# A change to a kernel

A Trainium2 kernel in raw Bass. Each change is traced through the code before it is run; then its result is given, and at the end why.

## The inputs

From the reference program:

~~~python
D_MODEL = 1024
BATCH = 1
SEQ = 512
DEPTH = 1
MEM_LEN = 256
N_HEADS_MLA = 8
QK_NOPE_DIM = 64
QK_ROPE_DIM = 32
QK_HEAD_DIM = QK_NOPE_DIM + QK_ROPE_DIM
V_HEAD_DIM = 64
Q_LORA_RANK = 3 * D_MODEL // 8
KV_LORA_RANK = D_MODEL // 4
MLA_WIDTH = N_HEADS_MLA * V_HEAD_DIM
CONV_WIDTH = D_MODEL // 2
CONV_K = 3
N_HEADS_MEM = 4
MEM_HEAD_DIM = 128
MEM_WIDTH = N_HEADS_MEM * MEM_HEAD_DIM
N_BRANCH = 3
ROPE_BASE = 10000.0
Q_BLOCK = 128
EPS = 1e-6
IN_SIZES = (Q_LORA_RANK, KV_LORA_RANK, QK_ROPE_DIM,
            CONV_WIDTH, CONV_WIDTH, CONV_WIDTH,
            MEM_WIDTH,
            MLA_WIDTH, CONV_WIDTH, MEM_WIDTH,
            N_BRANCH * D_MODEL)
IN_WIDTH = sum(IN_SIZES)
HEAD_DIM = 64
N_FOX_HEADS = 8
N_DIL_HEADS = 8
FOX_WIDTH = N_FOX_HEADS * HEAD_DIM
DIL_WIDTH = N_DIL_HEADS * HEAD_DIM
MIX_WIDTH = FOX_WIDTH + DIL_WIDTH
IN_WIDTH_2 = 3 * FOX_WIDTH + N_FOX_HEADS + 3 * DIL_WIDTH
DILATION_PATTERNS = ((128, 1), (512, 4), (2048, 16))
RMS_EPS = 1e-6
def setup_inputs(seed=0):
    out = dict(first_inputs(seed))
    for name, value in second_inputs(seed + 1).items():
        if name != "x":
            out[name + "_2"] = value
    return out
def setup_inputs(seed=0):
    import zlib
    import numpy as np
    out = dict(_drawn_inputs(seed))
    spreads = {}
    factors = {'q_norm_g': 5.464,
     'kv_norm_g': 4.503,
     'q_head_g': 5.471,
     'k_head_g': 5.435,
     'mem_norm_g': 4.305,
     'mem_q_g': 5.167,
     'mem_k_g': 5.284,
     'conv_b': 3.089,
     'norm1_g_2': 4.041,
     'b_forget_2': 50.408,
     'norm2_g_2': 2.898}
    for name, (base, spread) in spreads.items():
        noise = np.random.default_rng([zlib.crc32(name.encode()), seed]).standard_normal(out[name].shape)
        drawn = base * np.exp(spread * noise) if base else spread * noise
        out[name] = __import__('jax').numpy.asarray(drawn.astype(out[name].dtype))
    for name, factor in factors.items():
        out[name] = (out[name] * factor).astype(out[name].dtype)
    return out
~~~

## The kernel

This version passes the check below. Parts that the changes do not touch are left out, as marked.

~~~python
from contextlib import ExitStack
import numpy as np
import concourse.bass as bass
from concourse import mybir
F32 = mybir.dt.float32
F32R = mybir.dt.float32r
BF16 = mybir.dt.bfloat16
U32 = mybir.dt.uint32
I32 = mybir.dt.int32
ALU = mybir.AluOpType
ACT = mybir.ActivationFunctionType
AX = mybir.AxisListType
# ... lines 13 to 15 left out
T = 512
TB = T // P
MEM = 256
MB = MEM // P
HEADS = 8
QL, KVL = 3, 2
# ... lines 22 to 24 left out
DH = 64
MEM_HEADS = 4
EPS = 1e-6
ATT2 = 16
# ... lines 29 to 64 left out
STEPS = []
# ... lines 66 to 68 left out
def build_schedule():
# ... lines 70 to 133 left out
    L = load("uv", 0, KVL * 512)
    for tb in range(TB):
        proj("uv", tb, [L])
# ... lines 137 to 145 left out
    def mem_values():
        STEPS.append(("sq", f"mk{MEM_HEADS - 1}"))
        Ls = [load("mv", c, 1024) for c in range(4)]
        for tb in range(MB):
# ... lines 150 to 166 left out
    def rows(a):
        for qb in range(TB):
            STEPS.append(("S", a, qb))
            if qb:
                STEPS.append(("W", a, qb - 1))
    def columns(a, kb):
        STEPS.append(("X", a, kb))
        STEPS.append(("L", a, kb))
# ... lines 175 to 181 left out
    STEPS.append(("W", 0, TB - 1))
    for h in range(HEADS):
        nxt = prep_mla(h + 1) if h + 1 < HEADS else iter(())
# ... lines 185 to 195 left out
        STEPS.append(("PV", h, 0))
# ... lines 197 to 199 left out
        STEPS.append(("PV", h, 1))
        more()
        if h + 1 < HEADS:
# ... lines 203 to 208 left out
        STEPS.append(("PV", h, 2))
        STEPS.append(("PV", h, 3))
        if h + 1 < HEADS:
            filler()
        rows(h + 1)
        STEPS.append(("O", h))
        if h + 1 < HEADS:
            filler()
            filler()
            STEPS.append(("W", h + 1, TB - 1))
# ... lines 219 to 222 left out
    for h in range(MEM_HEADS):
        a = HEADS + h
        filler()
        filler()
        STEPS.append(("W", a, TB - 1))
        for kb in range(MB):
            columns(a, kb)
        if h + 1 < MEM_HEADS:
            rows(a + 1)
        for kb in range(MB):
            STEPS.append(("PV", a, kb))
        STEPS.append(("O", a))
# ... lines 235 to 241 left out
    filler()
    STEPS.append(("split", "b", 8, 12))
    while fill:
        filler()
    for j in range(3 * KD):
        STEPS.append(("sigmoid", j))
        post("rb", j, [tile("br", j, 4, P, True)])
        if j >= 3 and j % 3 == 0:
            STEPS.append(("split", "y", j // 3 - 1, j // 3))
    STEPS.append(("split", "y", KD - 1, KD))
    for f in range(KD):
        post("res", f, [tile("wo", f, KD, P, True)])
        STEPS.append(("square", "x2", f))
        if 0 < f < KD - 1:
            STEPS.append(("sum", "x2", f))
    STEPS.append(("norm", "x2"))
    STEPS.append(("high_h", "x2"))
    forget = len(PROJ) + 1
    part(forget, 0, 2)
    tile("v2", 0, 2, T)
    post("forget", 0, [tile("wf", 0, KD, 8, True)])
    for i in range(1, 8):
        tile("v2", i, 2, T)
    STEPS.append(("key_biases",))
    def qk2(p, s):
        tile("qk2", 2 * p + s, KD, P)
    qk2(0, 0)
    qk2(0, 1)
    rows(12)
    qk2(1, 0)
    STEPS.append(("W", 12, TB - 1))
    qk2(1, 1)
    def out_part(f, k0, k1):
        if k0 == 0:
            load("wo2", f, KD * P)
            PROJ.append(("wo2", f, [len(LOADS) - 1]))
            TEMPS[len(PROJ) - 1] = len(TEMPS)
# ... lines 279 to 284 stand in the diff
        for i in range(TB):
# ... lines 286 to 296 stand in the diff
            out_part(0, 0, 3)
        elif j == 14:
            out_part(1, 0, 3)
# ... lines 300 to 307 stand in the diff
            STEPS.append(("split", "o", *{12: (0, 3), 13: (3, 6), 15: (6, KD)}[j]))
    for f in range(KD):
        if f in first_parts:
            STEPS.append(("proj", first_parts[f]))
            post("res2", f, [first_parts[f]])
        else:
            post("res2", f, [tile("wo2", f, KD, P, True)])
        STEPS.append(("square", "h2", f))
        if 0 < f < KD - 1:
            STEPS.append(("sum", "h2", f))
    STEPS.append(("norm", "h2"))
    STEPS.append(("high_h", "h2"))
    side_by_side("wq")
    part(len(PROJ), 0, 4)
    STEPS.append(("keys", 0))
    for i in range(2, 2 * PEER_HEADS):
        if i > 2:
            tile("wq", i, KD, P)
        STEPS.append(("keys", i - 1))
        if i == 2:
            tile("wq", i, KD, P)
    STEPS.append(("keys", 2 * PEER_HEADS - 1))
SPLIT = ("lat", "kpe", "conv", "gate", "qm", "r", "br", "wo", "wf", "v2", "qk2", "wo2", "wq")
PHASES = (("x", KD), ("b", 12), ("y", KD), ("x2", KD), ("o", KD), ("h2", KD))
def norm_shape(key):
    if key in ("x", "x2", "h2"):
        return KD, D, T
    if key == "mem":
        return KD, D, MEM
    if key == "ql":
        return QL, QL * P, T
    if key == "kvl":
        return KVL, KVL * P, T
    if key.startswith("mq"):
        return 1, P, T
    if key.startswith("mk"):
        return 1, P, MEM
    return 1, QKD, T
def program(nc, t_in, out):
    build_schedule()
    ctx = ExitStack()
    with ctx:
        def sem(name):
            return ctx.enter_context(nc.semaphore(name))
        LOW = 2 * KD * T + NKEEP + NCOLS + NCOLS % 2 + 640 + 24 + 3 * T + 2 + 2 * T
        HH = LOW + 16384
        SB = HH + 12288 + 24 * T
# ... lines 355 to 359 left out
        blocks = place("blocks", LOW, [SB - LOW], F32)
# ... lines 361 to 363 left out
        def region(off, n, k=None, of=None):
            at, base = of or ((low, 0) if off < LOW else (blocks, LOW))
            v = at[:, off - base:off - base + n]
            return v if k is None else v.rearrange("p (k n) -> p k n", k=k)
# ... lines 368 to 374 left out
        msf = region(o, 64).bitcast(BF16)
        msd = region(o + 64, 256).bitcast(BF16)
        cnt = region(o + 320, 256).bitcast(BF16)
        idb = region(o + 576, 64).bitcast(BF16)
        o += 640
        nmx, rsum, rinv = region(o, 8), region(o + 8, 8), region(o + 16, 8)
        o += 24
        lists_off = o
        lists = region(o, 3 * T, 3)
        expert_no = [region(o + 2 * P * tb, P).bitcast(U32) for tb in range(TB)]
        expert_gate = [region(o + 2 * P * tb + P, P) for tb in range(TB)]
        expert_lists = region(o, 2 * P * TB, TB)
        row_no = expert_no[DENSE]
        row_gate = expert_gate[DENSE]
        hidden_no = region(o + 2 * P * TB, P).bitcast(U32)
        o += 3 * T + 2
        spare_off = o
        o += 2 * T
        assert o == LOW
        NW = 5
        ring = region(o, NW * 1024, NW)
        o += NW * 1024
        NE = 5
        ebuf = region(o, NE * T, NE)
        o += NE * T
        NQ = 3
        sq = region(o, NQ * T, NQ)
        o += NQ * T
        rs = region(o, T)
        o += T
        dtmp = region(o, T)
        o += T
        PT_off = o
        o += 4 * T
        mkT_off = o
        mkT = region(o, 4 * MEM, 4)
        o += 4 * MEM
# ... lines 412 to 417 stand in the diff
        qm1 = region(o + 3 * T, 2 * T, 2)
        mv_off = o + 3 * T
        o += 5 * T
        assert o <= HH
        o = HH + 12288
        oT = region(o, 12 * T, 12)
        oT_off = o
        memT = region(o + 8 * T, KD * MEM, KD)
        o += 12 * T
        R1 = o
        lat = region(o, 6 * T, 6)
        o += 6 * T
        km1_off = o
        km1 = region(o, 2 * T, 2)
        o += 2 * T
        mq = region(o, 4 * T, 4)
        K2 = region(o, 4 * T, 4)
        o += 4 * T
        zsm = lists
        memgate = lat[:, 0:4, :]
        cwork = zsm
        zc = region(lists_off + 2 * T, T + 2)
        assert o <= SB, o
        yT = region(R1, 4096, KD)
        def rt(off, n, k=None):
            return region(TAIL + off, n, k, (tail, TAIL))
        UR = rt(0, 4 * 1024, 4)
        AF = rt(12288, 4 * T, 4)
        pq = AF
        GR = rt(14336, 4 * TD, 4)
        sk = rt(8192, 2048, 16)
        cand = rt(14336, 1024)
        eq = rt(15360, 1024)
        sc = staged[:, 8192:8192 + 2 * PEER_HEADS * T].rearrange("p (i t) -> p i t", i=2 * PEER_HEADS)
        tva = rt(16384, 1024, 4).rearrange("p t (h k) -> p t h k", h=16)
        tia = rt(17408, 1024, 4).rearrange("p t (h k) -> p t h k", h=16).bitcast(U32)
        tif = rt(18432, 128)
        cs = rt(18560, 64, 4)
        ci = rt(18624, 64, 4).bitcast(U32)
        ca = rt(18688, 64).bitcast(U32)
        cbf = rt(18752, 128, 2)
        sel = rt(18880, 128, 2)
        ee = rt(19008, 512, 8)
        es = rt(19520, 16)
        assert TAIL + 19856 <= SB
        zeros = region(HH + 6144, 4 * TD)
        on_chip = staged[:, :].rearrange("p (e t) -> p e t", e=NL)
        VR = UR
        picked = rt(19856, P)
        rated = rt(19984, P)
        token = rt(20112, 4)
        gf = staged[:, 0:D]
        fss = staged[:, D:D + 16]
        fsq = staged[:, 2 * D:2 * D + 8 * T].rearrange("p (u n) -> p u n", u=8)
        U4 = place("u_tiles_split", TAIL + 4096, [4, 2, KD, P], F32R)
        U2 = place("u_split", TAIL + 4096, [2, 2, KD, P], F32R)
        U2_third = place("u_split_third", TAIL + 10240, [2, KD, P], F32R)
        V2 = [place("v_split0", TAIL + 4096, [2, 2, D], F32R), place("v_split1", HH, [2, 2, D], F32R)]
        A2 = place("a_split", TAIL + 16384, [4, 2, TD], F32R)
        rows_in = region(4096, 4 * D, 4)
        VA = region(HH + 4096, TB * T).rearrange("p (t h d) -> p t h d", t=TB, h=HEADS)
# ... lines 479 to 484 stand in the diff
        NR = 8
        rgate = region(4096, NR * T, NR)
        yl = place("y_low", R1, [KD, T], F32R)
        ol = place("o_low", oT_off, [12, T], F32R)
        oh = (place("o_high", HH + 4096, [8, T], F32R), place("o_high_mem", PT_off, [4, T], F32R))
        craw = region(oT_off, NCONST - NKEEP)
        pos_i = ebuf[:, 0, :].bitcast(I32)
        ident = const[:, CN["ident"]:CN["ident"] + P]
        ones = const[:, CN["ones"]:CN["ones"] + P]
        rot = const[:, CN["rot"]:CN["rot"] + P]
        iota = const[:, CN["iota"]:CN["iota"] + P]
        iota16 = const[:, CN["iota16"]:CN["iota16"] + 16]
        def col(name, i=0, p0=0, p1=P):
            return cols[p0:p1, COLS[name] + i:COLS[name] + i + 1]
        bank = [ctx.enter_context(nc.psum_tensor(f"bank{i}", [P, T], F32)) for i in range(8)]
        pj = [bank[0], bank[1]]
        ax = [bank[2], bank[7]]
        scb = [bank[3], bank[4], bank[5]]
        scb2 = [bank[3], bank[4], bank[5], bank[2], bank[7]]
        ob = bank[6]
        kept = nc.dram_tensor("kept_hidden", (NS, P, TD), F32, kind="Internal").ap()
        raw_r = nc.dram_tensor("branch_gates", (3 * KD, P, T), F32, kind="Internal").ap()
        last_hidden = nc.dram_tensor("hidden_of_last_block", (NT, P, P), F32, kind="Internal").ap()
        gates = nc.dram_tensor("gates", (NKEYS, P, TD), F32, kind="Internal").ap()
        s_x = [sem(f"x_tiles_{c}_loaded") for c in range(4)]
        s_par = sem("params_loaded")
        s_const = sem("constants_loaded")
        s_raw = sem("masks_loaded")
        s_mem = sem("mem_loaded")
        s_pos = sem("positions_loaded")
        s_cast = sem("masks_cast")
        s_init = sem("buffers_set")
        s_zset = sem("zeros_set")
        s_init2 = sem("second_block_buffers_set")
        s_w = [sem(f"weights_in_slot{i}") for i in range(NW)]
        s_proj = sem("projections_done")
# ... lines 521 to 549 left out
        s_Ph = sem("probability_high_parts")
        s_ct = sem("counts_transposed")
        s_PV = sem("value_products_done")
        s_O = sem("head_outputs_done")
# ... lines 554 to 622 left out
        tiles = [s for s in STEPS if s[0] in ("S", "X")]
# ... lines 624 to 631 left out
        tile_bank = {s: ring_of(i)[1] for i, s in enumerate(tiles)}
        tile_before = {s: ring_of(i)[0] for i, s in enumerate(tiles)}
        s_no = {s[1:]: i + 1 for i, s in enumerate(x for x in tiles if x[0] == "S")}
        x_no = {s[1:]: i + 1 for i, s in enumerate(x for x in tiles if x[0] == "X")}
        w_no = {s[1:]: i + 1 for i, s in enumerate(x for x in STEPS if x[0] == "W")}
        pv_no = {s[1:]: i + 1 for i, s in enumerate(x for x in STEPS if x[0] == "PV")}
        arrives, n = [], [0] * NW
        for L, (kind, _, _) in enumerate(LOADS):
            n[L % NW] += 48 if kind == "uq" else 16
            arrives.append(n[L % NW])
        O_no = {s[1]: i + 1 for i, s in enumerate(x for x in STEPS if x[0] == "O")}
        post_no = {s[1:3]: s[4] for s in STEPS if s[0] == "post"}
        last_use = {}
        for n, (_, _, loads) in enumerate(PROJ):
            for L in loads:
                last_use[L] = n
# ... lines 648 to 690 left out
        def n_keys(a):
            return MB if HEADS <= a < 12 else TB
        def q0(a, kb):
            return kb * P if a >= 12 else 0
# ... lines 695 to 708 left out
        def _(sp):
# ... lines 710 to 714 left out
            def weights(L):
                kind, i, n = LOADS[L]
                if L >= NW:
                    was, c, _ = LOADS[L - NW]
                    if was == "mv" and c < 3:
                        sp.wait_ge(s_chunk, c + 1)
                    else:
                        sp.wait_ge(s_proj, last_use[L - NW] + 1)
                if kind == "uq":
                    w = ring[:, L % NW, 0:n].rearrange("p (k m) -> p k m", m=P)
                    rows = t_in[kind][i].rearrange("p (k m) -> p k m", m=QKD)
                    for m0, m1, c in ((0, 0, QKD), (QKD, NOPE + HALF, HALF), (QKD + HALF, NOPE, HALF)):
                        sp.dma_start(w[:, :, m0:m0 + c], rows[:, :, m1:m1 + c]).then_inc(s_w[L % NW], 16)
                    return
                sp.dma_start(ring[:, L % NW, 0:n], t_in[kind][i]).then_inc(s_w[L % NW], 16)
# ... lines 730 to 745 left out
            r_load = {L: i for L, (kind, i, _) in enumerate(LOADS) if kind == "r"}
            first_br = next(L for L, (kind, _, _) in enumerate(LOADS) if kind == "br")
            sp.wait_ge(s_zset, 1)
            for L in range(len(LOADS)):
                weights(L)
                if L - NW in r_load:
                    keep_r(r_load[L - NW])
                if 0 <= L - first_br - 2 < 3 * KD:
                    r_back(L - first_br - 2)
                if NW <= L < NW + NKEYS // 4:
                    zero_gates(L - NW)
                if L == NW - 1:
# ... lines 758 to 765 left out
                if LOADS[L][:2] == ("wq", 3):
# ... lines 767 to 836 left out
        def _(pool):
# ... lines 838 to 858 left out
            def second_block_buffers(lows):
                pool.wait_ge(s_wlo, lows)
                buffers_set[0] = 1
                pool.wait_ge(s_O, 12)
# ... lines 863 to 875 left out
            for s in STEPS:
# ... lines 877 to 901 left out
                elif s[0] == "X" and 12 <= s[1] < 24 and s[2] == TB - 1:
# ... lines 903 to 937 left out
        def _(pe):
            mm = nc.tensor.matmul
# ... lines 940 to 943 left out
            def proj(n, part=None):
# ... lines 945 to 955 left out
                else:
                    for L in loads:
                        pe.wait_ge(s_w[L % NW], arrives[L])
                ps = pj[n % 2]
                w = ring[:, loads[0] % NW, :]
                def run(nk, m, rhs, N=T):
                    for k in range(k_begin, min(k_end, nk)):
                        last = mm(ps[0:m, 0:N], w[:, k * m:(k + 1) * m], rhs(k),
                                  start=(k == 0), stop=(k == nk - 1))
                    return last
                def split(m, nk=KD):
# ... lines 967 to 970 left out
                    for k in range(k_begin, min(k_end, nk)):
# ... lines 972 to 975 left out
                        for j, (part, x) in enumerate(((0, high), (0, x_low[:, t, :]), (1, high))):
                            last = mm(ps[0:m, :], flat(u, part)[:, k * m:(k + 1) * m], x,
                                      start=(k == 0 and j == 0), stop=(k == nk - 1 and j == 2))
                    return last
                def values():
                    u = unit[n]
                    c = i % 4
                    if i == 0:
                        pe.wait_ge(s_Ph, x_no[(HEADS + MEM_HEADS - 1, MB - 1)])
                        pe.wait_ge(s_O, O_no[HEADS + MEM_HEADS - 1])
                    for tb in range(TB):
# ... lines 987 to 991 left out
                        for k in range(2):
# ... lines 993 to 995 left out
                            for j, (part, x) in enumerate(((0, hh), (0, hl), (1, hh))):
                                last = mm(bank[3 + tb][:, :], x[:, t, tb * P:(tb + 1) * P],
# ... lines 998 to 1002 left out
                def tok(lhs, nk, chunk):
                    for k in range(nk):
                        L = loads[k // chunk]
                        last = mm(ps[:, :], lhs(k), ring[:, L % NW, (k % chunk) * T:(k % chunk + 1) * T],
                                  start=(k == 0), stop=(k == nk - 1))
                        if kind == "mv" and i == MB - 1 and k % chunk == chunk - 1 and k < nk - 1:
# ... lines 1009 to 1031 left out
            def sum_squares(key, k):
                nk, width, N = norm_shape(key)
# ... lines 1034 to 1038 left out
                mm(ax[i % 2][0:rows, 0:N], ones[0:rows, 0:rows], sq[0:rows, j % NQ, 0:N],
                   start=(k == 0), stop=(k == nk - 1)).then_inc(s_squsd if k < nk - 1 else s_aux, 1)
# ... lines 1041 to 1044 left out
            def norm(key):
                nk = norm_shape(key)[0]
                if key == "mem":
                    i = auxi[("norm", key)]
                    need_aux(i)
                    pe.wait_ge(s_msq, 2 * nk - 1)
                    mm(ax[i % 2][:, 0:MEM], ones, dtmp[:, 0:MEM], start=True, stop=True).then_inc(s_aux, 1)
                    return
                if key in sums:
                    i, j = auxi[("norm", key)], sq0[key] + nk - 1
                    need_aux(i)
                    pe.wait_ge(s_sum, sums[key] + nk - 2)
                    mm(ax[i % 2][:, :], ones, rs, start=True, stop=False)
                    if key == "h2":
                        pe.wait_ge(s_post, post_no[("res2", 3)])
                        pe.wait_ge(s_O, O_no[12 + ATT2 - 1])
                        rows_transposed(0, 0, bank[3]).then_inc(s_hx0, 1)
                    pe.wait_ge(s_sq, j + 1)
                    mm(ax[i % 2][:, :], ones, sq[:, j % NQ, :], start=False, stop=True).then_inc(s_aux, 1)
# ... lines 1064 to 1067 left out
                for k in range(nk):
                    sum_squares(key, k)
            def rope():
# ... lines 1071 to 1073 left out
                mm(ax[i % 2][0:QKD, :], rot[0:QKD, 0:QKD], lat[0:QKD, 5, :], start=True, stop=True).then_inc(s_aux, 1)
            def operands(a):
                if a < HEADS:
                    return qm1[:, a % 2, :], km1[:, a % 2, :], QKD
                if a < 12:
                    return mq[:, a - HEADS, :], mkT[:, a - HEADS, :], P
                return Q2[:, (a - 12) % 4, :], K2[:, (a - 12) % 4, :], NOPE + 1
            def score_bank(step):
                if tile_before[step] >= 0:
                    was = tiles[tile_before[step]]
                    if was[0] == "S":
                        pe.wait_ge(s_E, s_no[was[1:]])
                    else:
                        pe.wait_ge(s_Ph, x_no[was[1:]])
                return tile_bank[step]
            def S(a, qb):
                q, k, K = operands(a)
                if qb == 0:
                    if a < HEADS:
                        pe.wait_ge(s_norm, norm_no[f"k{a}"])
                    elif a < 12:
                        pe.wait_ge(s_norm, norm_no[f"mk{a - HEADS}"])
                    else:
                        p = (a - 12) // 2
                        pe.wait_ge(s_cast, 4)
                        pe.wait_ge(s_init2, 1)
                        pe.wait_ge(s_evac, ev(pi[("qk2", 2 * p + 1)]))
                        pe.wait_ge(s_kb[(a - 12) % 4], 16 * ((a - 12) // 4 + 1))
                ps = score_bank(("S", a, qb))
                N = (qb + 1) * P if a >= 12 else n_keys(a) * P
                last = mm(ps[:, 0:N], q[0:K, qb * P:(qb + 1) * P], k[0:K, 0:N], start=True, stop=(a < 12))
                if 12 <= a < 20:
                    last = mm(ps[:, qb * P:N], idb, msf, start=False, stop=True)
                elif a >= 20:
                    last = mm(ps[:, 0:N], idb, msd[:, T - N:T], start=False, stop=True)
                last.then_inc(s_S, 1)
            def X(a, kb):
                if kb == 0:
                    pe.wait_ge(s_W, w_no[(a, TB - 1)])
                ps = score_bank(("X", a, kb))
                for qb in range(q0(a, kb) // P, TB):
                    last = nc.tensor.transpose(ps[:, qb * P:(qb + 1) * P], Pb[qb][:, kb * P:(kb + 1) * P], ident)
# ... lines 1116 to 1132 stand in the diff
                c = CN["cnt"] - NKEEP
                for m in range(4):
                    last = nc.tensor.transpose(ob[:, (3 - m) * P:(4 - m) * P], craw[:, c + m * P:c + (m + 1) * P],
                                               ident)
                last.then_inc(s_ct, 1)
            pe.wait_ge(s_const, 16)
            for s in STEPS:
                if s[0] == "proj":
                    proj(s[1])
                elif s[0] == "part":
                    proj(s[1], s[2:])
                elif s[0] == "norm":
                    norm(s[1])
                elif s[0] == "rope":
                    rope()
                elif s[0] == "S":
                    S(s[1], s[2])
                elif s[0] == "cast":
                    counts()
                elif s[0] == "X":
                    X(s[1], s[2])
                elif s[0] == "PV":
                    PV(s[1], s[2])
                elif s[0] == "keys":
                    i = s[1]
                    if i == 0:
                        pe.wait_ge(s_sk, 16)
                    if i == 2 * PEER_HEADS - 1:
                        for tb in range(2):
                            rows_transposed(1, tb, bank[ROW_BANKS[tb]])
                    pe.wait_ge(s_evac, ev(pi[("wq", i)]))
                    if i >= 4:
                        pe.wait_ge(s_qe, i - 3)
                    else:
                        pe.wait_ge(s_hxc, i + 1)
                    for tb in range(TB):
                        last = mm(bank[3 + i % 4][:, tb * P:(tb + 1) * P], pq[:, i % 4, tb * P:(tb + 1) * P],
# ... lines 1170 to 1176 left out
            def hidden(e, slot):
                pe.wait_ge(s_ulo, e + 1)
                at_least(pe, s_gelu, e - 1)
                for k in range(KD):
                    for w, x in ((0, hh), (0, hl), (1, hh)):
                        last = mm(bank[slot % 2][:, :], U4[:, slot, w, k, :], x[:, k, :],
                                  start=(k == 0 and x is hh and w == 0), stop=(k == KD - 1 and w == 1))
                last.then_inc(s_hid, 1)
            def outputs(j, slot, first=False):
                pe.wait_ge(s_vlo, j + 1)
                pe.wait_ge(s_alo, j + 1)
                for tb in range(DENSE):
                    for wa, wv in ((0, 0), (0, 1), (1, 0)):
                        for dh in range(2):
                            done = mm(bank[2 + 2 * tb + dh][:, :], A2[:, slot, wa, tb * P:(tb + 1) * P],
# ... lines 1192 to 1194 left out
            def last_outputs(j, slot):
                pe.wait_ge(s_vlo, j + 1)
                pe.wait_ge(s_alo, j + 1)
                for tb in range(DENSE):
                    for dh in range(2):
                        for wa, wv in ((0, 0), (0, 1), (1, 0)):
                            done = mm(bank[2 + 2 * tb + dh][:, :], A2[:, slot, wa, tb * P:(tb + 1) * P],
# ... lines 1202 to 1214 left out
        def _(act):
# ... lines 1216 to 1231 left out
            def cast():
              act.wait_ge(s_raw, 16)
              act.wait_ge(s_const, 16)
              for dst, name, n in ((msf, "msf", 128), (msd, "msd", 512)):
                c = CN[name] - NKEEP
                nc.scalar.copy(dst, craw[:, c:c + n]).then_inc(s_cast, 1)
              act.wait_ge(s_ct, 1)
              nc.scalar.copy(cnt, ob[:, :]).then_inc(s_cast, 1)
              nc.scalar.copy(idb, ident).then_inc(s_cast, 1)
            def evac(n):
                kind, i, _ = PROJ[n]
                if kind == "v2":
                    if i % 4 == 3:
                        V = (VA, VB)[i // 4]
                        for tb in range(TB):
# ... lines 1247 to 1250 left out
                            nc.scalar.copy(V[:, tb], bank[3 + tb][:, :].rearrange("p (h d) -> p h d", h=HEADS))\
# ... lines 1252 to 1255 left out
                if n in TEMPS:
# ... lines 1257 to 1268 left out
                    else:
                        nc.scalar.copy(dst, ps[:, :]).then_inc(s_evac, 1)
                elif kind == "lat":
                    nc.scalar.copy(lat[:, i, :], ps[:, :]).then_inc(s_evac, 1)
                elif kind == "kpe":
                    nc.scalar.copy(lat[0:QKD, 5, :], ps[0:QKD, :]).then_inc(s_rc, 1)
                    chain[0] += 1
                    act.wait_ge(s_rc, chain[0])
                    nc.scalar.copy(lat[0:ROPE, 5, :], ps[NOPE:QKD, :]).then_inc(s_evac, 1)
                elif kind == "uq":
                    nc.scalar.copy(qm1[0:QKD, i % 2, :], ps[0:QKD, :])
                    if i:
                        act.wait_ge(s_turn, i)
                    nc.scalar.copy(rtmp[NOPE:QKD, :], ps[QKD:P, :]).then_inc(s_evac, 1)
                    if i == 0:
                        act.wait_ge(s_evac, ev(pi[("kpe", 0)]))
                    nc.scalar.copy(km1[NOPE:QKD, i % 2, :], lat[0:ROPE, 5, :])
                elif kind == "uk":
                    nc.scalar.copy(km1[0:NOPE, i % 2, :], ps[0:NOPE, :]).then_inc(s_evac, 1)
                elif kind == "uv":
                    src = ps[:, :].rearrange("p (h d) -> p h d", h=HEADS)
                    nc.scalar.copy(VA[:, i], src).then_inc(s_evac, 1)
                elif kind == "gate":
                    A(memgate[:, i - 4, :], ps[:, :], ACT.Silu).then_inc(s_evac, 1)
                elif kind == "qm":
                    nc.scalar.copy(mq[:, i, :], ps[:, :]).then_inc(s_evac, 1)
                elif kind == "mk":
                    nc.scalar.copy(mkT[:, i, :], ps[:, 0:MEM]).then_inc(s_evac, 1)
                elif kind == "mv":
                    nc.scalar.copy(mv[:, i, :], ps[:, :]).then_inc(s_evac, 1)
                elif kind == "qk2":
# ... lines 1300 to 1303 left out
                    scale = (DH ** -0.5, 1.0)[s]
                    for u in range(2):
                        ins = A(dst[0:DH, (2 * p + u) % 4, :], ps[u * DH:(u + 1) * DH, :], ACT.Copy, scale=scale)
                    ins.then_inc(s_evac, 1)
                else:
# ... lines 1309 to 1311 left out
                    nc.scalar.copy(pq[:, i % 4, :], ps[:, :]).then_inc(s_evac, 1)
            def high_weights(u):
                kind, _, loads = PROJ[UNITS[u]]
                n = unit_size(u)
                L = loads[0]
                act.wait_ge(s_w[L % NW], arrives[L])
                if came_before[UNITS[u]] is not None:
                    act.wait_ge(s_proj, came_before[UNITS[u]] + 1)
                nc.scalar.copy(flat(u, 0)[:, 0:n], ring[:, L % NW, 0:n]).then_inc(s_whi, 1)
# ... lines 1321 to 1329 left out
            def squares(key, parts=None):
                nk, width, N = norm_shape(key)
                rows = min(width, P)
                for k in parts or range(nk):
# ... lines 1334 to 1362 left out
            def norm(key):
                nk, width, N = norm_shape(key)
                rows = min(width, P)
                if ("sq", key) not in STEPS and key not in ("x2", "h2", "mem"):
                    squares(key)
                if key == "x":
                    high_weights(0)
                    high_weights(1)
                elif key == "h2":
                    high_weights(waiting.pop(0))
                i, j = auxi[("norm", key)], norm_no[key]
                ln_exp_table()
                act.wait_ge(s_aux, i + 1)
                if j > 1:
                    act.wait_ge(s_norm, j - 1)
                r = rs[0:rows, 0:N]
                if key == "x":
                    act.wait_ge(s_par, 16)
                A(r, ax[i % 2][0:rows, 0:N], ACT.Ln, bias=col("eps", 0, 0, rows),
                  scale=1.0 / width if key == "mem" else 1.0).then_inc(s_auxfree[i % 2], 1)
                act.wait_ge(s_auxfree[i % 2], i // 2 + 1)
                A(r, r, ACT.Exp, scale=-0.5).then_inc(s_rs, 1)
            def rope_tables():
                act.wait_ge(s_cos, 1)
                A(sinT[NOPE:QKD, :], rtmp[NOPE:QKD, :], ACT.Sin).then_inc(s_tab, 1)
                act.wait_ge(s_cos, 2)
                A(cosT[NOPE:QKD, :], cosT[NOPE:QKD, :], ACT.Sin).then_inc(s_tab, 1)
            def E(a, qb):
                scores = tile_bank[("S", a, qb)]
                act.wait_ge(s_max, s_no[(a, qb)])
                if a > 0:
                    done = n_keys(a - 1) - 1
                    act.wait_ge(s_X, x_no[(a - 1, min(qb, done) if a > 12 else done)])
                N, c = (qb + 1) * P if a >= 12 else n_keys(a) * P, 4 * (a % 2) + qb
                if a < 20:
                    A(Pb[qb][:, 0:N], scores[:, 0:N], ACT.Exp, bias=nmx[:, c:c + 1],
                      accum_out=rsum[:, c:c + 1]).then_inc(s_E, 1)
                else:
                    A(Pb[qb][:, 0:N], scores[:, 0:N], ACT.Exp, bias=nmx[:, c:c + 1]).then_inc(s_E, 1)
# ... lines 1402 to 1411 stand in the diff
                A(zsm[0:8, 1, :], zsm[0:8, 1, :], ACT.Ln, bias=1.0).then_inc(s_fch, 1)
            def rank_exponentials(h):
                act.wait_ge(s_sm, h + 1)
                A(ee[:, h, :], ee[:, h, :], ACT.Exp).then_inc(s_ex, 1)
            ln_exp_table()
            waiting = []
            for s in STEPS:
                if s[0] == "proj":
                    evac(s[1])
                    waiting += split_after.get(s[1], [])
                    if PROJ[s[1]][0] != "qk2" or PROJ[s[1]][1] < 4:
                        while waiting and waiting[0] != unit[pi[("wq", 2)]]:
                            high_weights(waiting.pop(0))
                elif s[0] == "sigmoid":
                    j = s[1]
                    act.wait_ge(s_rback[j % NR], 16 * (j // NR + 1))
                    if j == 0:
                        act.wait_ge(s_par, 16)
                    A(rgate[:, j % NR, :], rgate[:, j % NR, :], ACT.Sigmoid, bias=col("bg", j)).then_inc(s_sig, 1)
                elif s[0] == "sq":
                    squares(s[1])
                elif s[0] == "square":
                    squares(s[1], [s[2]])
                elif s[0] == "norm":
                    norm(s[1])
                elif s[0] == "rope_tables":
                    rope_tables()
                elif s[0] == "cast":
                    cast()
                elif s[0] == "S":
                    E(s[1], s[2])
                elif s[0] == "X":
                    high_probs(s[1], s[2])
                    if s[2] == 1:
                        while waiting:
                            high_weights(waiting.pop(0))
                elif s[0] == "post" and s[1] == "forget":
                    forget(s[3][0])
                elif s[0] == "split":
                    for k in range(s[2], s[3]):
                        if s[1] == "b":
# ... lines 1453 to 1455 left out
                            nc.scalar.copy(oh[k // 8][:, k % 8, :], oT[:, k, :]).then_inc(s_hh, 1)
# ... lines 1457 to 1460 left out
                        else:
                            act.wait_ge(s_O, O_no[12 + 2 * k + 1])
                            act.wait_ge(s_proj, pi[("qk2", ATT2 - 1)] + 1)
                        nc.scalar.copy(hh[:, k, :], (yT if s[1] == "y" else oT)[:, k, :]).then_inc(s_hh, 1)
                elif s[0] == "high_h":
                    for k in range(KD):
# ... lines 1467 to 1470 left out
                        nc.scalar.copy(hh[:, k, :], hT[:, k, :]).then_inc(s_hh, 1)
                        if s[1] == "h2" and k >= TB:
                            act.wait_ge(s_hx0, TB)
                            nc.scalar.copy(xT[:, k - TB, :], bank[3 + k - TB][:, :]).then_inc(s_hxc, 1)
                    if s[1] == "x":
                        high_weights(2)
                elif s[0] == "keys":
# ... lines 1478 to 1481 left out
                    nc.scalar.copy(sc[:, i, :], bank[3 + i % 4][:, :]).then_inc(s_qe, 1)
            def high_u(e, slot):
                act.wait_ge(s_u[slot], (e - slot) * 4 + 16)
                at_least(act, s_hid, e - 3)
                nc.scalar.copy(U4[:, slot, 0].rearrange("p k e -> p (k e)"), UR[:, slot, :]).then_inc(s_uhi, 1)
# ... lines 1487 to 1501 left out
            for tb in range(TB):
                nc.scalar.copy(xT[:, row_tile(tb, 1), :], bank[ROW_BANKS[tb]][:, :]).then_inc(s_hxc, 1)
# ... lines 1504 to 1512 left out
            def high_v(j, it, slot):
                act.wait_ge(s_v[slot], it * 16 + 16)
                at_least(act, s_eo, j - 3)
                nc.scalar.copy(V2[slot // 2][:, slot % 2, 0], VR[:, slot, :]).then_inc(s_vhi, 1)
            def high_a(j, slot):
                act.wait_ge(s_act, j + 1)
                nc.scalar.copy(A2[:, slot, 0], AF[:, slot, 0:TD]).then_inc(s_ahi, 1)
# ... lines 1520 to 1559 left out
        def _(dve):
# ... lines 1561 to 1567 left out
            def end(ins, s, name):
                ended[name] = (s, ended.pop(name, (s, 0))[1] + 1)
                ins.then_inc(s, 1)
# ... lines 1571 to 1577 left out
            def norm(key):
                nk, width, N = norm_shape(key)
# ... lines 1580 to 1583 left out
                for k in range(nk):
# ... lines 1585 to 1614 left out
                    ins = V.scalar_tensor_tensor(dst, src, g, r, ALU.mult, ALU.mult)
                    if key in H_NO and k < KD - 1:
                        ins.then_inc(s_hk, 1)
                    if key in H_NO and k == KD - 1:
                        end(ins, s_norm, "s_norm")
# ... lines 1620 to 1623 left out
                else:
                    end(ins, s_norm, "s_norm")
            def low_part(key, k):
                src, low, high = {"b": (oT, ol, oh[k // 8][:, k % 8, :]), "y": (yT, yl, hh[:, k % 8, :]),
                                  "o": (oT, ol, hh[:, k % 8, :])}[key]
# ... lines 1629 to 1667 left out
                dve.wait_ge(s_swap, 32)
                half, both = col("bf", 0, NOPE, NOPE + HALF), col("bf", 0, NOPE, QKD)
                link(V.tensor_scalar(half, half, -1.0, None, ALU.mult))
                link(V.tensor_scalar(both, both, QKD ** -0.5, None, ALU.mult))
                dve.wait_ge(s_evac, ev(pi[("kpe", 0)]))
                V.tensor_scalar(x, x, col("kh", 0, NOPE, QKD), None, ALU.mult).then_inc(s_kpe, 1)
                dve.wait_ge(s_tab, 2)
                dve.wait_ge(s_aux, i + 1)
                turned = lists[R, 1, :]
                V.tensor_tensor(turned, ax[i % 2][R, :], sinT[R, :], ALU.mult).then_inc(s_auxfree[i % 2], 1)
                link(V.tensor_tensor(x, x, cosT[R, :], ALU.mult))
                link(V.tensor_scalar(cosT[R, :], cosT[R, :], col("qh", 0, NOPE, QKD), None, ALU.mult))
                link(V.tensor_scalar(sinT[R, :], sinT[R, :], col("bf", 0, NOPE, QKD), None, ALU.mult))
                dve.wait_ge(s_auxfree[i % 2], i // 2 + 1)
                V.tensor_tensor(x, x, turned, ALU.add).then_inc(s_rope, 1)
                dve.wait_ge(s_rope, 1)
            def turn(h):
                R = slice(NOPE, QKD)
                x = qm1[R, h % 2, :]
                dve.wait_ge(s_evac, ev(pi[("uq", h)]))
                link(V.tensor_tensor(rtmp[R, :], rtmp[R, :], sinT[R, :], ALU.mult))
                dve.wait_ge(s_sq, sq0[f"q{h}"] + 1)
                link(V.tensor_tensor(x, x, cosT[R, :], ALU.mult))
                V.tensor_tensor(x, x, rtmp[R, :], ALU.add).then_inc(s_turn, 1)
            def S(a, qb):
                dve.wait_ge(s_S, s_no[(a, qb)])
                N = (qb + 1) * P if a >= 12 else n_keys(a) * P
                c = 4 * (a % 2) + qb
                V.tensor_reduce(nmx[:, c:c + 1], tile_bank[("S", a, qb)][:, 0:N], AX.X, ALU.max, negate=True).then_inc(s_max, 1)
            def normalise(a, qb):
                dve.wait_ge(s_E, s_no[(a, qb)])
                N = (qb + 1) * P if a >= 12 else n_keys(a) * P
                c = 4 * (a % 2) + qb
                p, total, inverse = Pb[qb][:, 0:N], rsum[:, c:c + 1], rinv[:, c:c + 1]
                if a >= 20:
                    link(V.scalar_tensor_tensor(p, p, 1.0, cnt[:, T - N:T], ALU.mult, ALU.mult, accum_out=total))
# ... lines 1704 to 1717 stand in the diff
                e = [ebuf[:, TEMPS[n] % NE, :] for n in ns]
                if kind == "conv":
                    c, u, b, g = e
                    if i == 0:
                        dve.wait_ge(s_init, 1)
                    z, w = zc, cwork
                    link(V.tensor_tensor(z[:, 1:T + 1], c, u, ALU.mult))
                    link(V.tensor_scalar(w[:, 0, :], z[:, 0:T], col("cw", i), None, ALU.mult))
                    link(V.scalar_tensor_tensor(w[:, 0, :], z[:, 1:T + 1], col("cw", 4 + i), w[:, 0, :],
                                                ALU.mult, ALU.add))
                    link(V.scalar_tensor_tensor(w[:, 0, :], z[:, 2:T + 2], col("cw", 8 + i), w[:, 0, :],
                                                ALU.mult, ALU.add))
                    link(V.scalar_tensor_tensor(w[:, 0, :], w[:, 0, :], col("cb", i), b, ALU.add, ALU.mult))
                    end(V.tensor_tensor(oT[:, 4 + i, :], w[:, 0, :], g, ALU.mult), s_post, "s_post")
                elif kind == "gate":
                    dve.wait_ge(s_O, HEADS)
                    end(V.tensor_tensor(oT[:, i, :], oT[:, i, :], e[0], ALU.mult), s_post, "s_post")
                elif kind == "mgate":
                    dve.wait_ge(s_O, HEADS + MEM_HEADS)
                    dve.wait_ge(s_evac, ev(pi[("gate", 7)]))
                    end(V.tensor_tensor(oT[:, 8 + i, :], oT[:, 8 + i, :], memgate[:, i, :], ALU.mult), s_post, "s_post")
                elif kind == "rb":
                    f, b = i // 3, i % 3
                    dve.wait_ge(s_sig, i + 1)
                    r = rgate[:, i % NR, :]
                    if b == 0:
                        end(V.tensor_tensor(yT[:, f, :], r, e[0], ALU.mult), s_post, "s_post")
                    else:
                        link(V.tensor_tensor(dtmp, r, e[0], ALU.mult))
                        end(V.tensor_tensor(yT[:, f, :], yT[:, f, :], dtmp, ALU.add), s_post, "s_post")
                    dve.wait_ge(s_post, post_no[("rb", i)])
                elif kind in ("res", "res2"):
                    end(V.tensor_tensor(xT[:, i, :], xT[:, i, :], e[0], ALU.add), s_post, "s_post")
                else:
                    assert kind == "forget"
                    z = e[0][0:8, :]
# ... lines 1754 to 1760 left out
                    end(V.tensor_tensor_scan(z2, z1, z0, 0.0, ALU.mult, ALU.add), s_post, "s_post")
            for s in STEPS:
                if s[0] in ("norm", "rope", "O", "post"):
# ... lines 1764 to 1777 left out
                elif s[0] == "W":
                    normalise(s[1], s[2])
                elif s[0] == "O":
                    O(s[1])
# ... lines 1782 to 1809 left out
            def retrieve(h):
# ... lines 1811 to 1841 left out
                for w in range(2):
# ... lines 1843 to 1852 left out
                    link(V.tensor_reduce(sel[:, w, :], q3, AX.X, ALU.add))
# ... lines 1854 to 1867 left out
            def set_gates(h):
                dve.wait_ge(s_ex, h + 1)
                e3 = ee[:, h, :].rearrange("p (t k) -> p t k", t=TB)
                link(V.tensor_reduce(es[:, 0:4], e3, AX.X, ALU.add))
# ... lines 1872 to 1884 left out
            link(V.tensor_reduce(token[:, 0:1], eq[:, 0:P], AX.X, ALU.add))
# ... lines 1886 to 2033 left out
        _np.full((128, 1), EPS, _np.float32)], axis=1)
# ... lines 2035 to 2063 left out
~~~

## The check

Each version is built for the chip and then run in the instruction-level simulator with its race detector on. The run must end, and the outputs must be finite and agree with the reference within bounds. A version can fail by a data race, a semaphore race, a deadlock, NaN or inf, wrong values, a read of memory that it has not written, or a refusal by the build. The simulator fills memory that was never written with NaN and refuses most reads of bytes that still belong to an earlier tile.

## Change 1, to the kernel above

~~~diff
--- before.py
+++ after.py
@@ -279,6 +279,10 @@
             POST_OF.append(None)
             first_parts[f] = len(PROJ) - 1
         STEPS.append(("part", first_parts[f], k0, k1))
+    def value_pair(a, kb0, kb1):
+        for kb in range(kb0, kb1):
+            STEPS.append(("PV", a - 1, kb))
+            STEPS.append(("PV", a, kb))
     first_parts = {}
     for j in range(ATT2):
         a = 12 + j
@@ -286,11 +290,10 @@
             STEPS.append(("X", a, i))
             if j + 1 < ATT2:
                 STEPS.append(("S", a + 1, i))
-            STEPS.append(("L", a, i))
-            if i:
-                if j + 1 < ATT2:
-                    STEPS.append(("W", a + 1, i - 1))
-                STEPS.append(("PV", a, i - 1))
+            if i and j + 1 < ATT2:
+                STEPS.append(("W", a + 1, i - 1))
+            if i == 2 and j % 2:
+                value_pair(a, 0, 2)
         if j // 2 + 2 < 8:
             qk2(j // 2 + 2, j % 2)
         if j == 13:
@@ -300,8 +303,9 @@
             out_part(0, 3, 6)
         if j + 1 < ATT2:
             STEPS.append(("W", a + 1, TB - 1))
-        STEPS.append(("PV", a, TB - 1))
-        STEPS.append(("O", a))
+        if j % 2:
+            value_pair(a, 2, TB)
+            STEPS.append(("O", a))
         if j == ATT2 - 1:
             out_part(1, 3, 6)
         if j in (12, 13, 15):
@@ -412,6 +416,7 @@
         Pb = [region(o, T), region(spare_off, T), region(spare_off + T, T), region(lists_off + T, T)]
         o += T
         Q2 = region(o, 4 * T, 4)
+        pair_off = o
         rtmp = region(o, T)
         cosT = region(o + T, T)
         sinT = region(o + 2 * T, T)
@@ -479,6 +484,7 @@
         VB = region(R1, TB * T).rearrange("p (t h d) -> p t h d", t=TB, h=HEADS)
         mv = region(mv_off, MB * T, MB)
         PT = region(PT_off, 4 * T, 4)
+        PT_odd = region(pair_off, 4 * T, 4)
         hh = place("h_high", HH, [KD, T], F32R)
         hl = place("h_low", 4096, [KD, T], F32R)
         B2 = [place("branch_weights0", lists_off, [2, 4 * P], F32R), place("branch_weights1", mkT_off, [2, 4 * P], F32R)]
@@ -1116,17 +1122,25 @@
                 last.then_inc(s_X, 1)
             def PV(a, kb):
                 pe.wait_ge(s_Ph, x_no[(a, kb)])
-                if kb == 0 and a > 0:
+                if kb == 0 and a >= 12:
+                    pe.wait_ge(s_O, O_no[a // 2 * 2 + 1] - 1)
+                elif kb == 0 and a > 0:
                     pe.wait_ge(s_O, O_no[a] - 1)
                 if kb == 0 and a in (0, HEADS, 12, 20):
                     last_v = {0: ("uv", TB - 1), HEADS: ("mv", MB - 1), 12: ("v2", 3), 20: ("v2", 7)}[a]
                     pe.wait_ge(s_evac, ev(pi[last_v]))
                 c0, nk, slot = q0(a, kb), n_keys(a), (x_no[(a, kb)] - 1) % 4
+                if a >= 12:
+                    r0 = DH * (a % 2)
+                    v = (VA if a < 20 else VB)[:, kb, (a - 12) % 8, :]
+                    mm(ob[r0:r0 + DH, c0:T], v, (PT, PT_odd)[a % 2][:, kb, c0:T],
+                       start=(kb == 0), stop=(kb == nk - 1)).then_inc(s_PV, 1)
+                    return
                 if HEADS <= a < 12:
                     v = mv[:, kb, (a - HEADS) * P:(a - HEADS + 1) * P]
                 else:
-                    pair = (a if a < HEADS else (a - 12) % 8) // 2 * 2
-                    v = (VA if a < 20 else VB)[:, kb, pair:pair + 2, :].rearrange("p h d -> p (h d)")
+                    pair = a // 2 * 2
+                    v = VA[:, kb, pair:pair + 2, :].rearrange("p h d -> p (h d)")
                 mm(ob[:, c0:T], v, PT[:, slot, c0:T], start=(kb == 0), stop=(kb == nk - 1)).then_inc(s_PV, 1)
             def counts():
                 pe.wait_ge(s_raw, 16)
@@ -1402,10 +1416,15 @@
             def high_probs(a, kb):
                 x = x_no[(a, kb)]
                 act.wait_ge(s_X, x)
-                if x > 4:
+                if a >= 14:
+                    act.wait_ge(s_PV, pv_no[(a - 2, kb)])
+                elif a >= 12:
+                    act.wait_ge(s_PV, pv_no[(11, MB - 1)])
+                elif x > 4:
                     act.wait_ge(s_PV, x - 4)
                 c0 = q0(a, kb)
-                nc.scalar.copy(PT[:, (x - 1) % 4, c0:T], tile_bank[("X", a, kb)][:, c0:T]).then_inc(s_Ph, 1)
+                place_ = (PT, PT_odd)[a % 2][:, kb, c0:T] if a >= 12 else PT[:, (x - 1) % 4, c0:T]
+                nc.scalar.copy(place_, tile_bank[("X", a, kb)][:, c0:T]).then_inc(s_Ph, 1)
             def forget(n):
                 act.wait_ge(s_fmag, 1)
                 link(A(zsm[0:8, 1, :], zsm[0:8, 1, :], ACT.Exp))
@@ -1704,14 +1723,12 @@
                 link(V.reciprocal(inverse, total))
                 V.tensor_scalar(p, p, inverse, None, ALU.mult).then_inc(s_W, 1)
             def O(a):
-                if HEADS <= a < 12:
-                    dve.wait_ge(s_PV, pv_no[(a, n_keys(a) - 1)])
-                    end(V.tensor_copy(oT[:, a, :], ob[:, :]), s_O, "s_O")
+                dve.wait_ge(s_PV, pv_no[(a, n_keys(a) - 1)])
+                if a >= HEADS:
+                    end(V.tensor_copy(oT[:, a if a < 12 else (a - 12) // 2, :], ob[:, :]), s_O, "s_O")
                     return
-                dve.wait_ge(s_PV, pv_no[(a, n_keys(a) - 1)])
-                h = a if a < HEADS else a - 12
-                r0 = DH * (h % 2)
-                end(V.tensor_copy(oT[r0:r0 + DH, h // 2, :], ob[r0:r0 + DH, :]), s_O, "s_O")
+                r0 = DH * (a % 2)
+                end(V.tensor_copy(oT[r0:r0 + DH, a // 2, :], ob[r0:r0 + DH, :]), s_O, "s_O")
             def post(kind, i, ns):
                 for n in ns:
                     dve.wait_ge(s_evac, ev(n))
~~~

### Trace

1. Hunks, in order.
 - Schedule: adds `value_pair(a, kb0, kb1)`. In the ATT2 loop the "L" steps and per-head PV steps go. Odd j gets `value_pair(a, 0, 2)` at i == 2 and `value_pair(a, 2, TB)` at the end, and "O" is issued for odd a only.
 - Layout: `pair_off = o` after `Q2`, and `PT_odd = region(pair_off, 4 * T, 4)`.
 - PE `PV`: s_O wait per pair; for a >= 12 the output is `ob[r0:r0+DH, c0:T]`, reading PT or PT_odd at slot kb; the first-block pair formula is simplified.
 - ACT `high_probs`: s_PV waits by `pv_no`, with destination PT or PT_odd.
 - DVE `O`: one full-bank copy per pair into `oT[:, (a-12)//2, :]`.

2. Schedule, first trips. At j=0 (a=12): X(12,i), S(13,i), W(13,i-1); then qk2(2,0); then W(13,3). At j=1 (a=13): X(13,0), S(14,0); X(13,1), S(14,1), W(14,0); X(13,2), S(14,2), W(14,1), PV(12,0), PV(13,0), PV(12,1), PV(13,1); X(13,3), S(14,3), W(14,2); qk2(2,1); W(14,3); PV(12,2), PV(13,2), PV(12,3), PV(13,3); O(13). At j=15, a=27 and there is no S; the tail gives O(27). `PV` handles both heads of every pair exactly once per kb.

3. Do keys of `O_no` go missing? Only odd a >= 12 now have entries. The printed readers for a >= 12 are `O_no[a // 2 * 2 + 1] - 1`, `O_no[12 + 2 * k + 1]`, and `O_no[12 + ATT2 - 1]` = O_no[27]: all odd. For a=12, O_no[13] = 13, so PV(12,0) waits s_O >= 12. The split at j=12 needs k up to 2, hence O_no[17], and at j=13 k up to 5, hence O_no[23]; both were issued already. Readers in omitted lines cannot be judged.

4. Can the waits form a cycle? high_probs(14,kb) waits on `pv_no[(12, kb)]`, issued by PE in j=1, before X(14,0) in j=2. high_probs(15,kb) waits on PV(13,kb), also from j=1. high_probs(12) and high_probs(13) wait on PV(11,1). PV(13,1) in the middle of j=1 waits on s_Ph for X(13,1), which ACT performs before X(13,2). The removed "L" steps have no branch in the printed PE dispatcher. No printed wait points forward.

5. Is the new matmul legal and is its accumulation sound? K is 128 partitions of tokens, and M is 64 columns of `VA[:, kb, h, :]`. The output starts at partition 0 or 64, matching a column tile. Two groups are open in bank 6 together: PV(12,0) starts in quadrants 0-1, then PV(13,0) starts in quadrants 2-3. The Trainium skill's PSUM page says a first matmul clears the bits of its bank only on the quadrants it writes, so head 13's start does not clear head 12's sums. The first kb has c0 = 0 and covers all 512 columns; kb=3 covers 384:512, `stop` at nk-1. This accumulation holds.

6. Is the combined `O` safe? It waits for `pv_no[(a, 3)]` with a odd, the last PV of the pair. PE matmuls complete in program order, so both halves are present. The copy is SBUF from one PSUM input, fp32, with 128 partitions. The next pair's PV(14,0) waits s_O >= O_no[15]-1 = 13, which is O(13). That closes bank reuse.

7. PT reuse for even heads: head 12 writes slots 0..3 after PV(11,1), which PE finishes after every earlier PV. Head 14 writes slot kb after PV(12,kb). Those reads are covered.

8. What bytes does PT_odd hold? The printed lines are `Q2 = region(o, 4 * T, 4)`, `pair_off = o`, `rtmp = region(o, T)`, `cosT = region(o + T, T)`. No `o +=` stands between Q2 and pair_off. With o = x, Q2 is [x, x+2048) and PT_odd is region(x, 2048), the same interval. The overlay with rtmp, cosT, sinT and the start of qm1 concerns first-block data, dead by then; Q2 is a second-block buffer. Is Q2 still live while head 13's probabilities are written?

9. `operands(a)` returns `Q2[:, (a - 12) % 4, :]` for a >= 12, with NOPE+1 = 65 rows. Head 14 uses slot 2, head 15 slot 3, head 16 slot 0. qk2(1,0) has filled slots 2 and 3 before the loop, and qk2(2,0) at j=0 refills slots 0 and 1 for heads 16 and 17.
 high_probs(13,kb) writes `PT_odd[:, kb, c0:T]`, that is Q2 slot kb: kb=0 replaces slot 0 columns 0:512 (head 16's queries), kb=1 replaces slot 1 columns 128:512, kb=2 replaces slot 2 columns 256:512 (head 14's), and kb=3 replaces slot 3 columns 384:512 (head 15's). All 128 partitions are written, including row 64, which the score matmul also reads.

10. Does a wait order the kb=2 write against S(14,2)? PE issues X(13,2) and then S(14,2), which reads `q[0:K, 2*P:3*P]` = Q2[0:65, 2, 256:384]. ACT's write waits s_X for X(13,2) and s_PV for PV(11,1) only; neither includes S(14,2). In the other direction, S(14,2) with qb=2 waits only in `score_bank`, for the previous user of its own bank. X(13,2) is the immediately preceding tile and has a different bank, because the ring's mapping (omitted in part) must have PE fill it while ACT copies from X(13,2)'s bank. ACT's own earlier waits reach at most E(14,1), whose score is S(14,1). PE's S(14,2) read and ACT's write of the same bytes are therefore unordered.

11. The previous step inferred the bank from a ring whose lines are omitted. If the ring did give both tiles one bank, S(14,2) would wait for s_Ph of X(13,2) and would read probabilities instead of queries. `scb2` lists five banks, which makes that reading unlikely. In either case the values also fail: head 16 at j=3 reads slot 0, overwritten by high_probs(13,0) after its evacuation at j=0, with no later refill before S(16,*).

12. Remaining places: in `PV` for a < 12, `pair = a // 2 * 2` equals the old value for a < 8. The final PV pair for a = 20 and up reads VB after the v2 7 wait. Neither adds a fault.

13. Ranking: the alias of PT_odd with Q2 is first met as ACT's high_probs(13,2) write beside PE's S(14,2) read, with no wait between them. Wrong scores for heads 14 onward follow from the same alias but would show only in the output comparison. The forecast is a data race reported by the race detector, with wrong values as the fallback.

Verdict before the run: it fails with a data race (chance of passing: 2 in 100).

### Result

The version failed with a data race.

~~~text
RaceCondition: Single-core race (core 0)
WRITE(blocks) without proper synchronization with prior op WRITE(blocks) which is Activation instruction #527, but this WRITE is only synchronized with Activation instructions through #526.
Prior Instruction I-10358 : ACT Activation wait:S[projections_done]>=130 out=[dt.float32@blocks_set+13824:[[40960, 64], [1, 512]]] in=[dt.float32@bank1_set:[[512, 64], [1, 512]], 0, 0.125, 0] func=ActivationFunctionType.Copy 
Current Instruction I-10362 : ACT TensorCopy wait:S[value_products_done]>=40 out=[dt.float32@blocks_set+13824:[[40960, 128], [1, 512]]] in=[dt.float32@bank5_set:[[512, 128], [1, 512]]]  update:S[probability_high_parts]++1
~~~

## Trying a fix

Steps 8 and 9 found it: I-10358 is the qk2(2,0) evacuation (scale 0.125) into Q2 slot 0 at 13824; I-10362, waiting for value_products_done>=40, is high_probs(13,0) in PT_odd slot 0. PT_odd needs separate storage; shifting it past Q2 would leave only T columns before HH.

~~~diff
--- before.py
+++ after.py
@@ -417,5 +417,4 @@
         o += T
         Q2 = region(o, 4 * T, 4)
-        pair_off = o
         rtmp = region(o, T)
         cosT = region(o + T, T)
@@ -485,5 +484,5 @@
         mv = region(mv_off, MB * T, MB)
         PT = region(PT_off, 4 * T, 4)
-        PT_odd = region(pair_off, 4 * T, 4)
+        PT_odd = region(oT_off + 8 * T, 4 * T, 4)
         hh = place("h_high", HH, [KD, T], F32R)
         hl = place("h_low", 4096, [KD, T], F32R)
~~~

The second block writes oT tiles 0 to 7 only; tiles 8 to 11 carry first-block memory outputs, already projected. They give PT_odd exactly 4 * T columns, disjoint from oT's live tiles, Q2, K2, VA and VB. Likely only the later pq shares them, filled after the last PV. The risks are a left-out user of those columns or a left-out wait that assumed one O per head. Chance of passing: 80 in 100.

The patched version passed the check.

The run confirms that `PT_odd` in tiles 8 to 11 of `oT` cures the fault; the patched version was not run on a chip. No wait is added, and the head pairing and its overlap are kept. Dropping `pair_off` only tidies. The forecast's "Likely only the later pq shares them" guessed at the left-out value of `TAIL`; the pass shows no conflict but does not prove that placement. No other printed place needs mending.

## Why change 1 failed

The deciding rule is the message's: off the PE, a second compute write to the same bytes needs a wait or an explicit drain that covers the completion of the first, even on one engine. Before the change, separate storage protected these lines: the probabilities went to `PT` alone, which ends before `Q2` starts, so no order between that copy and the `qk2` evacuation was needed.

A chip would be harmed too, though not run there: even with the two writes in order, probabilities replace head 16's queries, and no `qk2` refills slot 0 before `S(16, ...)` reads it at j = 3.

The trace in hindsight. The forecast before the run was right. Step 8 decided it by finding `PT_odd` and `Q2` to be the same interval, and step 9 listed the write that the message names: "kb=0 replaces slot 0 columns 0:512 (head 16's queries)".

Step 13 is false: "first met as ACT's high_probs(13,2) write beside PE's S(14,2) read". The reported collision is earlier, at kb = 0, between two ACT writes to `Q2` slot 0.

Steps 10 and 11 leaned on the left-out bank mapping; the result leaves their PE pair untested. The wrong values that step 11 derives come from the same alias, and the patched version does not have it.

To carry over. When a change adds a buffer at a hand-computed offset, check whether that offset variable was advanced past the tensor declared just before it, then list every writer and reader of the shared bytes, including earlier instructions on the same engine.
